# A change to a kernel

A Trainium2 kernel in raw Bass. Each change is traced through the code before it is run; then its result is given, and at the end why.

## The inputs

From the reference program:

~~~python
D_MODEL = 1024
BATCH = 1
SEQ = 256
DEPTH = 1
NSA_HEADS = 8
NSA_KV_GROUPS = 2
NSA_REP = NSA_HEADS // NSA_KV_GROUPS
NSA_DH = 64
CMP_LEN = 32
CMP_STRIDE = 16
CMP_HIDDEN = 256
SLC_BLOCK = 64
SLC_TOP_N = 16
WINDOW = 512
NSA_Q_CHUNK = 64
MLA_HEADS = 8
MLA_Q_RANK = 256
MLA_KV_RANK = 128
MLA_NOPE = 64
MLA_ROPE = 32
MLA_V = 64
MLA_Q_BLOCK = 128
ROPE_THETA = 10000.0
T5_BUCKETS = 32
T5_MAX_DIST = 128
PEER_HEADS = 8
PEER_N_KEYS = 128
PEER_N_EXPERTS = PEER_N_KEYS * PEER_N_KEYS
PEER_KEY_DIM = 128
PEER_TOPK = 16
PEER_TOKEN_CHUNK = 128
NORM_EPS = 1e-6
MASK_VALUE = -1e30
FORCE_BONUS = 1e4
NSA_Q_COLS = NSA_HEADS * NSA_DH
NSA_KV_COLS = 6 * NSA_KV_GROUPS * NSA_DH
NSA_GATE_COLS = 3 * NSA_HEADS
MERGE_GATE_COLS = 2 * D_MODEL
IN_SPLITS = (NSA_Q_COLS, NSA_KV_COLS, NSA_GATE_COLS, MLA_Q_RANK, MLA_KV_RANK, MLA_ROPE, MERGE_GATE_COLS)
IN_COLS = sum(IN_SPLITS)
kernel_name = "hybrid_nsa_mla_peer_layer"
~~~

The reference program's inputs, by name, type and shape:

~~~text
x: float32 [1, 256, 1024]
ln_mix_g: float32 [1, 1024]
w_in: float32 [1, 1024, 3768]
nsa_cmp_pos_k: float32 [1, 32, 64]
nsa_cmp_pos_v: float32 [1, 32, 64]
nsa_cmp_k_w1: float32 [1, 2048, 256]
nsa_cmp_k_w2: float32 [1, 256, 64]
nsa_cmp_v_w1: float32 [1, 2048, 256]
nsa_cmp_v_w2: float32 [1, 256, 64]
mla_q_norm_g: float32 [1, 256]
mla_kv_norm_g: float32 [1, 128]
mla_w_uq: float32 [1, 256, 768]
mla_w_ukv: float32 [1, 128, 1024]
w_branch_nsa: float32 [1, 512, 1024]
w_branch_mla: float32 [1, 512, 1024]
w_out: float32 [1, 1024, 1024]
ln_ffn_g: float32 [1, 1024]
peer_w_query: float32 [1, 1024, 1024]
peer_sub_keys: float32 [1, 8, 2, 128, 64]
peer_u: float32 [1, 16384, 1024]
peer_v: float32 [1, 16384, 1024]
t5_bias: float32 [32, 8]
ln_final_g: float32 [1024]
~~~

## The kernel

This version passes the check below. Parts that the changes do not touch are left out, as marked.

~~~python
import math
from contextlib import ExitStack
import numpy as np
import concourse.bass as bass
from concourse import mybir
P = 128
T = 256
NT = T // P
D = 1024
KT = D // P
H = 8
G = 2
R = H // G
DH = 64
CMP_LEN, CMP_STRIDE, CMP_HID = 32, 16, 256
NC = (T - CMP_LEN) // CMP_STRIDE + 1
NC0 = (P - CMP_LEN) // CMP_STRIDE + 1
LP = CMP_LEN // 2
Q_RANK, KV_RANK, NOPE, ROPE = 256, 128, 64, 32
QK = NOPE + ROPE
BUCKETS, MAX_DIST = 32, 128
NK = 128
TOPK = 16
EPS = 1e-6
MASKED = -1e30
Q_COLS = H * DH
REST = 3 * H + Q_RANK + KV_RANK + ROPE
K0 = Q_COLS
# ... lines 29 to 44 stand in the diff
KH = KT // 2
def build(nc, x, g_fin, w_in, w1k, w1v, w_uq, w_ukv,
          w_bn, w_bm, w_out, w_query, keys_t, u_t, v_t, t5, one_hot, keep_pack, early_pack, out):
    fp32, u32 = mybir.dt.float32, mybir.dt.uint32
# ... lines 49 to 51 left out
    with ctx:
        def sb(name, shape, dt=fp32):
            return ctx.enter_context(nc.sbuf_tensor(name, shape, dt))
        def sem(name):
            return ctx.enter_context(nc.semaphore(name))
        def strided(base, dims):
            return bass.AP(base.tensor, base.offset, [base.ap[0], *dims])
        def bcast(ap, n):
            return ap.unsqueeze(len(ap.shape)).to_broadcast([*ap.shape, n])
        def spread(ap, n):
            return ap.unsqueeze(1).to_broadcast([ap.shape[0], n, *ap.shape[1:]])
        big = sb("big", [P, NK * T])
        keep = sb("keep", [P, KEEP + 16])
        before = ctx.enter_context(ExitStack())
# ... lines 66 to 72 left out
        t5S = early("t5S", [BUCKETS + 1, H])
        work = early("work", [P, 5280])
        early_in = early("early_in", [P, EARLY])
        at = [0]
        def part(base, offset, *dims):
            n = int(np.prod(dims))
            v_ = base[:, offset:offset + n]
            if len(dims) == 2:
                return v_.rearrange("p (a b) -> p a b", b=dims[1])
            if len(dims) == 3:
                return v_.rearrange("p (a b c) -> p a b c", b=dims[1], c=dims[2])
            return v_
        ep = [0]
        def e_(*dims):
            ep[0] += int(np.prod(dims))
            return part(early_in, ep[0] - int(np.prod(dims)), *dims)
        def w_(*dims):
            at[0] += int(np.prod(dims))
            return part(work, at[0] - int(np.prod(dims)), *dims)
        def keep_(n):
            at[0] += n
            return part(keep, at[0] - n, n)
        win = part(big, 0, KT, PART_A)
        wb = part(big, 0, 2, 4, D)
        mgT = part(big, 8192, 2 * KT, T)
        qn = part(big, 12288, NT, H * QK)
        MG = 13824
        mslot = [part(big, MG + s * 2048, KT, 256) for s in range(2)]
        biasM = part(big, 17920, H, T)
        onat = [part(big, 19968 + s * 1024, NT, H * DH) for s in range(2)]
        wuq = part(big, 22016, 2, H * QK)
        wukv = part(big, 22016 + 1536, H * 2 * DH)
        mqT = part(big, 24576, H, T)
        xs = part(big, 24576, NT, D)
        mergedT = part(big, 24576, KT, T)
# ... lines 108 to 114 stand in the diff
        wo = part(area, 0, KT, D)
        wq = part(big, MG, KT, D)
        keysT = part(big, 12288, H, NK)
        qpT = part(big, 8192, H, T)
# ... lines 119 to 132 left out
        yT = part(big, 0, KT, T)
        ynat = part(big, 2048, NT, D)
        sq_fin = part(big, 4096, D)
        gfin = part(big, 8192, D)
        xnT3 = part(xnT, 0, KT, T)
        h3 = part(h, 0, NT, D)
        identS, iotaS, iota16S = keep_(P), keep_(NK), keep_(TOPK)
# ... lines 140 to 146 stand in the diff
        qT = w_(R, T)
        kT = w_(2, T)
        Vn = w_(NT, 2 * P)
        rest = w_(NT, REST)
        E = w_(2, 2, T)
        cT = part(work, at[0] - 2 * 2 * T, 3, T)
        hTk, hTv = w_(2, G * NC), w_(2, H * NC)
        kcT = w_(NC)
        vcs = w_(DH)
        Ec = w_(2, H * NC)
# ... lines 157 to 162 left out
        VB = part(sq, 0, H * DH)
        rot = [part(sq, n * P, H, ROPE // 2) for n in range(4)]
        ohS = part(sq, 0, DIST)[0:BUCKETS + 1, :]
# ... lines 166 to 170 left out
        raw = sb("raw", [P, RING * D])
        hi, lo = sb("hi", [P, 2 * D], f32r), sb("lo", [P, 2 * D], f32r)
# ... lines 173 to 180 left out
        iotaB = sb("iotaB", [P, NK], bf16)
        xh, xl = sb("xh", [P, KT * T], f32r), sb("xl", [P, KT * T], f32r)
        A = [part(A_, s * TB * NK, TB, NK) for s in range(2)]
        B = [[part(b, s * TB * HALF, TB, HALF) for b in B_] for s in range(2)]
# ... lines 185 to 191 stand in the diff
            sem(n) for n in ("w1_in", "w2_in", "wu_in", "wb_in", "wo_in", "wq_in", "keys_in"))
        raw_in = [sem(f"raw_in{n}") for n in range(RING)]
        xh_ready, xl_ready = sem("xh_ready"), sem("xl_ready")
        hi_ready, lo_ready, half_used = sem("hi_ready"), sem("lo_ready"), sem("half_used")
        wh_ready, wl_ready = sem("wh_ready"), sem("wl_ready")
        out_done, gfin_in = sem("out_done"), sem("gfin_in")
        dve_chain, act_chain = sem("dve_chain"), sem("act_chain")
        rev_ps, rev_sb = sem("rev_ps"), sem("rev_sb")
        ssq_ready, ms_ready, root_ready, xs_ready = (sem(n) for n in ("ssq_ready", "ms_ready", "root_ready", "xs_ready"))
        xT_ps, xnT_act, xnT_dve = sem("xT_ps"), sem("xnT_act"), sem("xnT_dve")
        job_done, job_act, job_dve = sem("job_done"), sem("job_act"), sem("job_dve")
        c_ssq, c_ms, c_root, cn_ready, kr_ready, rope_ready = (
            sem(n) for n in ("c_ssq", "c_ms", "c_root", "cn_ready", "kr_ready", "rope_ready"))
        hid_ps, hid_ready, kc_ps, kc_ready, vb_ready = (sem(n) for n in ("hid_ps", "hid_ready", "kc_ps", "kc_ready", "vb_ready"))
        L_done, L_free, max_ready, E_ready = (sem(n) for n in ("L_done", "L_free", "max_ready", "E_ready"))
        cmp_sub, cmp_exp, cmp_ready = sem("cmp_sub"), sem("cmp_exp"), sem("cmp_ready")
# ... lines 208 to 213 stand in the diff
        oT_ps, oT_ready = sem("oT_ps"), sem("oT_ready")
        br_done, br_free, merged_ready = sem("br_done"), sem("br_free"), sem("merged_ready")
        h_ps, h_ready = sem("h_ps"), sem("h_ready")
        qp_done, qp_ready, s_done, s_ready = (sem(n) for n in ("qp_done", "qp_ready", "s_done", "s_ready"))
        best_sub, best_exp, picks_ready, pT_done, pT_ready = (
            sem(n) for n in ("best_sub", "best_exp", "picks_ready", "pT_done", "pT_ready"))
        gelu_done, ab_ready, g_done, w_done = (sem(n) for n in ("gelu_done", "ab_ready", "g_done", "w_done"))
# ... lines 221 to 233 stand in the diff
            return m // 8, m // 4 % 2, m % 4
        def group(n):
            return n if n < 2 else 2 + (n - 2) // 2
        def act_jobs_before(n):
            return sum(j not in DVE_JOBS for j in range(n))
        def dve_jobs_before(n):
            return sum(j in DVE_JOBS for j in range(n))
        def wait_job_evacuated(eng, n):
            if n in DVE_JOBS:
# ... lines 243 to 260 stand in the diff
            sp.dma_start(wukv, w_ukv).then_inc(wu_in, 16)
            def merge_chunk(c):
                if c >= 2:
                    sp.wait_ge(job_done, J_MG + c - 2 + 1)
                lo = MERGE0 + c * 256
                sp.dma_start(mslot[c % 2], w_in_t[:, :, lo:lo + 256]).then_inc(merge_in[c % 2], 16)
            merge_chunk(0)
            merge_chunk(1)
            sp.wait_ge(job_done, J_V + 1)
            sp.dma_start(wb[:, 0], w_bn.rearrange("(k p) c -> p k c", p=P)).then_inc(wb_in, 16)
            sp.dma_start(wb[:, 1], w_bm.rearrange("(k p) c -> p k c", p=P)).then_inc(wb_in, 16)
            sp.wait_ge(hid_ps, 1)
            sp.dma_start(wo, w_out.rearrange("(k p) c -> p k c", p=P)).then_inc(wo_in, 16)
            for c in range(2, 8):
                merge_chunk(c)
            sp.wait_ge(job_done, JOBS)
            sp.dma_start(keysT, keys_t).then_inc(keys_in, 16)
            sp.wait_ge(oT_ps, 4)
            sp.dma_start(wq, w_query.rearrange("(k p) c -> p k c", p=P)).then_inc(wq_in, 16)
            sp.wait_ge(h_ps, 4)
            def load(src, slot, n):
                sp.dma_start(raw[:, slot * D:(slot + 1) * D], src[n]).then_inc(raw_in[slot], 16)
            for s in range(RING):
                load(u_t, s, s)
            with sp.Fori(1, NK // RING) as it:
                for s in range(RING):
                    sp.wait_ge(lo_ready, (it * RING + s - RING + 1) * 2)
                    load(u_t, s, it * RING + s)
            with sp.Fori(0, NK // RING) as it:
                for s in range(RING):
                    sp.wait_ge(lo_ready, (it * RING + s + NK - RING + 1) * 2)
                    load(v_t, s, it * RING + s)
            for i in range(NT):
                sp.wait_ge(out_ready, i + 1)
                sp.dma_start(out[i * P:(i + 1) * P, :], ynat[:, i]).then_inc(out_done, 16)
# ... lines 296 to 303 stand in the diff
            pool.dma_start(biasM, bass.AP(rev_dram, P - 1, [[DIST - 1, P], [P * DIST, H], [1, T]])).then_inc(bias_in, 16)
            with pool.Fori(0, 2 * NK // RING) as it:
                for s in range(RING):
                    for f in range(2):
                        pool.wait_ge(hi_ready, (it * RING + s) * 2 + f + 1)
                        a, b = s * D + f * KH * P, s % 2 * D + f * KH * P
                        nc.gpsimd.tensor_tensor(lo[:, b:b + KH * P], raw[:, a:a + KH * P],
                                                as_f32(hi[:, b:b + KH * P]), ALU.subtract).then_inc(lo_ready, 1)
            pool.wait_ge(half_used, 4 * NK)
# ... lines 313 to 327 stand in the diff
            nc.scalar.activation(rstd[:, 0:NT], ssq[:, 0:NT], ACT.Sqrt).then_inc(root_ready, 1)
            def gained_transposes(first, gain, done):
                act.wait_ge(const_in, CONSTS * 16)
                for q in (0, 2):
                    act.wait_ge(xT_ps, first + q + 1)
                    for m in range(4):
                        k = q % 2 * 4 + m
                        last = nc.scalar.activation(xnT3[:, k, (q // 2) * P:(q // 2 + 1) * P],
# ... lines 336 to 344 stand in the diff
                if n in (J_Q0, J_Q1):
                    last = nc.scalar.copy(qT[:, 2 * n:2 * n + 2], b[:, :].rearrange("p (a t) -> p a t", t=T))
                elif n == J_K:
                    last = nc.scalar.copy(kT, b[:, :].rearrange("p (a t) -> p a t", t=T))
                elif n in (J_R0, J_R1):
                    last = nc.scalar.copy(rest[:, n - J_R0], b[:, 0:REST])
                elif n == J_V:
                    last = nc.scalar.copy(Vn, b[:, :].rearrange("p (i c) -> p i c", i=NT))
                elif n == J_C:
                    for k in range(2):
                        last = nc.scalar.activation(cT[:, k], b[:, k * T:(k + 1) * T], ACT.Copy, scale=qgS[:, k:k + 1])
                elif n == J_CR:
                    nc.scalar.activation(cT[:, 2], b[:, 0:T], ACT.Copy, scale=kvgS[:, 0:1])
                    last = nc.scalar.copy(mkT[NOPE:QK], spread(b[NOPE:QK, T:2 * T], H))
                elif n < J_VM:
                    k = 2 * (n - J_KN)
                    last = nc.scalar.copy(mkT[0:NOPE, k:k + 2], b[0:NOPE, :].rearrange("p (a t) -> p a t", t=T))
                elif n < J_QN:
                    last = nc.scalar.copy(Vm[:, n - J_VM], b[:, :])
                elif n < J_QT:
                    i, half = divmod(n - J_QN, 2)
# ... lines 366 to 374 left out
                if n == J_R1:
                    act.wait_ge(job_act, act_jobs_before(J_R1) + 1)
# ... lines 377 to 381 left out
                    nc.scalar.copy(rstd[:, 2:6], ssq[:, 2:6]).then_inc(c_ssq, 1)
# ... lines 383 to 389 left out
            act.wait_ge(rev_out, 16)
            nc.scalar.activation(hidS, ps[6][0:G * NC, :], ACT.Gelu).then_inc(hid_act, 1)
            for n in range(J_KN, J_QT):
                evacuate(n)
            act.wait_ge(hT_ps, 1)
            for hid in range(2):
                nc.scalar.copy(hTk[:, hid], ps[7][:, hid * 32:hid * 32 + G * NC])
                src = ps[7][:, (2 + hid) * 32:(2 + hid) * 32 + G * NC].rearrange("p (g c) -> p g c", g=G)
                last = nc.scalar.copy(hTv[:, hid].rearrange("p (g r c) -> p g r c", g=G, r=R),
                                      src.unsqueeze(2).to_broadcast([P, G, R, NC]))
            last.then_inc(hid_ready, 1)
            act.wait_ge(kc_ps, 1)
            for g in range(G):
                nc.scalar.copy(kcT[g * DH:(g + 1) * DH, :], ps[6][g * DH:(g + 1) * DH, g * NC:(g + 1) * NC])
            nc.scalar.copy(vcs[0:H * NC, :], ps[6][0:H * NC, 64:64 + DH]).then_inc(kc_ready, 1)
# ... lines 405 to 411 stand in the diff
                    e = Ec[:, n].rearrange("p (h c) -> p h c", c=NC)[:, :, 0:ncv]
                    nc.scalar.activation(e, e, ACT.Exp).then_inc(cmp_exp, 1)
                else:
                    br, i, pr = unit(n)
                    act.wait_ge(max_ready, n - 1)
                    for j in range(2):
                        e = E[:, n % 2, j, 0:(i + 1) * P]
# ... lines 419 to 438 stand in the diff
                    act.wait_ge(job_act, act_jobs_before(JOBS))
                nc.scalar.activation(m, m, ACT.Sigmoid).then_inc(sig_ready, 1)
            act.wait_ge(h_ready, 4)
            for i in range(NT):
                link(nc.scalar.activation(S[:, i].rearrange("p a b -> p (a b)")[:, 0:D], h3[:, i], ACT.Square, accum_out=ssq[:, i:i + 1]))
            nc.scalar.copy(rstd[:, 0:NT], ssq[:, 0:NT]).then_inc(ssq_ready, 1)
            act.wait_ge(ms_ready, 2)
            nc.scalar.activation(rstd[:, 0:NT], ssq[:, 0:NT], ACT.Sqrt).then_inc(root_ready, 1)
            gained_transposes(4, gffn, 2)
            for j in range(4):
                act.wait_ge(qp_done, j + 1)
                nc.scalar.copy(qpT[:, 2 * j:2 * j + 2], ps[j][:, :].rearrange("p (a t) -> p a t", t=T)).then_inc(qp_ready, 1)
            for q in range(2 * 4):
                i, f = divmod(q, 4)
                act.wait_ge(s_done, q + 1)
                nc.scalar.copy(S[:, i, 4 * f:4 * f + 4],
                               ps[(q + 4) % 8][:, :].rearrange("p (a t) -> p a t", t=NK)).then_inc(s_ready, 1)
            nc.scalar.copy(xh[:, :], xnT[:, :]).then_inc(xh_ready, 1)
            def split(c, slot, it, early_=False):
                act.wait_ge(raw_in[slot], (it + 1) * 16)
                for f in range(2):
# ... lines 460 to 462 left out
                    nc.scalar.copy(hi[:, b:b + KH * P], raw[:, a:a + KH * P]).then_inc(hi_ready, 1)
# ... lines 464 to 469 left out
            def split_w(c, s):
                nc.scalar.copy(wh[:, s % 2 * T:(s % 2 + 1) * T], big[:, ds(c * T, T)]).then_inc(wh_ready, 1)
# ... lines 472 to 518 left out
            nc.scalar.copy(rstd[:, 0:4], ssq[:, 0:4]).then_inc(f_ssq, 1)
# ... lines 520 to 522 left out
        def _(dve):
            chain = [0]
            vec = nc.vector
            def link(ins):
                chain[0] += 1
                ins.then_inc(dve_chain, 1)
                dve.wait_ge(dve_chain, chain[0])
            def self_wait(ins, sem_, count):
                ins.then_inc(sem_, 1)
                dve.wait_ge(sem_, count)
            def norm_scale(turn):
                dve.wait_ge(ssq_ready, turn + 1)
                vec.tensor_scalar(ssq[:, 0:NT], rstd[:, 0:NT], 1.0 / D, EPS, ALU.mult, ALU.add).then_inc(ms_ready, 1)
                dve.wait_ge(root_ready, turn + 1)
                link(vec.reciprocal(ssq[:, 0:NT], rstd[:, 0:NT]))
                for i in range(NT):
                    vec.tensor_scalar(xs[:, i], h3[:, i], ssq[:, i:i + 1], None, ALU.mult).then_inc(xs_ready, 1)
            def gained_transposes(first, gain):
                for q in (1, 3):
                    dve.wait_ge(xT_ps, first + q + 1)
                    for m in range(4):
                        k = q % 2 * 4 + m
# ... lines 545 to 551 stand in the diff
            dve.wait_ge(const_in, CONSTS * 16)
            gained_transposes(0, gmix)
# ... lines 554 to 570 stand in the diff
                vec.tensor_scalar(rest[:, i, CQ0:CKV0], rest[:, i, CQ0:CKV0], ssq[:, 2 + i:3 + i], None, ALU.mult)
                last = vec.tensor_scalar(rest[:, i, CKV0:KR0], rest[:, i, CKV0:KR0], ssq[:, 4 + i:5 + i], None, ALU.mult)
            last.then_inc(cn_ready, 1)
            def rotate(x1, x2, c, s, heads, y1, y2):
# ... lines 575 to 580 left out
                return vec.tensor_tensor(y2, t[2], t[3], ALU.add)
            HR = ROPE // 2
            last = rotate(rest[:, :, KR0:KR0 + HR], rest[:, :, KR0 + HR:KR0 + ROPE], cosS, sinS, NT,
                          kpad[:, :, NOPE:NOPE + HR], kpad[:, :, NOPE + HR:QK])
            last.then_inc(kr_ready, 1)
            for i in range(NT):
                dve.wait_ge(job_act, act_jobs_before(J_QN + 2 * i + 1) + 1)
# ... lines 588 to 592 left out
            vec.tensor_tensor(VB[0:H * NC, :].rearrange("p (h d) -> p h d", d=DH), spread(vcs[0:H * NC, :], H),
                              bcast(hmaskS[0:H * NC, :], DH), ALU.mult).then_inc(vb_ready, 1)
            dve.wait_ge(bias_in, 16)
# ... lines 596 to 599 left out
            def combine(gr):
                dve.wait_ge(O_done, gr + 1)
# ... lines 602 to 606 left out
                else:
                    br, i, quad = (gr - 2) // 4, gr // 2 % 2 ^ 1, gr % 2
                    hs, dst = slice(4 * quad, 4 * quad + 4), onat[br // 2]
                    link(vec.reciprocal(sc[:, gr, hs], sums[:, br * 2 + i, hs]))
                    o = (strided(bank[:, quad * DH:quad * DH + 1], [[P, 4], [1, DH]]) if br < 2 else
                         strided(bank[:, 0:1], [[2 * P, 2], [P + DH, 2], [1, DH]]))
                w = sc[:, gr, hs]
                if br < 2:
                    gate = rest[:, i, 0:3 * H].rearrange("p (h b) -> p b h", b=3)
                    link(vec.tensor_tensor(w, w, gate[:, 0 if gr < 2 else br + 1, hs], ALU.mult))
                d = dst[:, i, hs.start * DH:hs.stop * DH]
                nh = hs.stop - hs.start
                if gr < 2 or br == 2:
                    shape = (lambda z: z.rearrange("p (a b d) -> p a b d", b=2, d=DH)) if br == 2 else (
                        lambda z: z.rearrange("p (h d) -> p h d", d=DH))
                    wb_ = bcast(w.rearrange("p (a b) -> p a b", b=2) if br == 2 else w, DH)
                    self_wait(vec.tensor_tensor(shape(d), o, wb_, ALU.mult), O_free, gr + 1)
                else:
# ... lines 625 to 631 stand in the diff
                k0 = CMP_LEN - 1 + (P if n == 0 else 0)
                dve.wait_ge(L_done, n + 1)
                self_wait(vec.scalar_tensor_tensor(
                    e, ps[2 + n][:, 0:H * 16].rearrange("p (h c) -> p h c", c=16)[:, :, 0:ncv], DH ** -0.5,
                    strided(biasM[:, 0, k0:k0 + 1], [[T, H], [CMP_STRIDE, ncv]]), ALU.mult, ALU.add), L_free, n + 1)
                link(vec.tensor_reduce(csum[:, n], e, AX.X, ALU.max))
                vec.tensor_tensor(e, e, bcast(csum[:, n], ncv), ALU.subtract).then_inc(cmp_sub, 1)
                dve.wait_ge(cmp_exp, n + 1)
                link(vec.tensor_tensor(e, e, spread(cmaskS[:, n, 0:ncv], H), ALU.mult))
                link(vec.tensor_reduce(csum[:, n], e, AX.X, ALU.add))
                self_wait(vec.tensor_scalar(csum[:, n], csum[:, n], 1e-30, None, ALU.max), cmp_ready, n + 1)
            for n in range(2, UNITS):
                br, i, pr = unit(n)
# ... lines 645 to 651 left out
                self_wait(vec.scalar_tensor_tensor(e, lg, scale, bias, ALU.mult, ALU.add), L_free, n + 1)
# ... lines 653 to 658 left out
            for c in range(KT):
# ... lines 660 to 665 left out
                self_wait(vec.tensor_tensor(mergedT[:, c], tmp[:, 0:T], tmp[:, T:2 * T], ALU.add), merged_ready, c + 1)
            for q in range(4):
# ... lines 668 to 670 left out
                last = vec.tensor_tensor(hh, hh, ps[q][:, :], ALU.add).then_inc(h_ready, 1)
# ... lines 672 to 676 left out
            for i in range(NT):
# ... lines 678 to 696 left out
                vec.tensor_tensor(best[i], best[i], bcast(gsum, TOPK), ALU.subtract).then_inc(best_sub, 1)
# ... lines 698 to 708 left out
            for i in range(NT):
# ... lines 710 to 712 left out
                self_wait(vec.tensor_tensor(picks[2][:, i].rearrange("p (h k) -> p h k", h=H), best[i], bcast(gsum, TOPK),
# ... lines 714 to 722 left out
            def spread_picks(it, s, half):
# ... lines 724 to 726 left out
                if not (half == 0 and isinstance(it, int) and it == 0 and s == 0):
                    dve.wait_ge(ab_ready, n + half * STEPS)
                vec.tensor_tensor(a, spread(iotaB[:, :], TB), bcast(i1T[:, tok], NK), ALU.is_equal)
                vec.tensor_tensor(b, spread(iotaB[:, half * HALF:(half + 1) * HALF], TB),
                                  bcast(i2T[:, tok], HALF), ALU.is_equal).then_inc(b_marked, 1)
                dve.wait_ge(b_marked, n + (half * STEPS + 1))
# ... lines 733 to 735 left out
            def weigh(it, s, half):
                n = it * UNROLL + s
                w = bigT[:, ds(n * TB, TB), half * HALF:(half + 1) * HALF]
                dve.wait_ge(g_done, n + (half * STEPS + 1))
# ... lines 740 to 780 left out
            link(vec.tensor_tensor(ssq[:, 4:6], strided(rstd[:, 0:1], [[2, NT]]), strided(rstd[:, 1:2], [[2, NT]]), ALU.add))
            vec.tensor_scalar(ssq[:, 4:6], ssq[:, 4:6], 1.0 / D, EPS, ALU.mult, ALU.add).then_inc(f_ms, 1)
# ... lines 783 to 785 left out
            for i in range(NT):
                for f in range(2):
                    c = slice(f * 512, (f + 1) * 512)
# ... lines 789 to 791 left out
        @block.tensor
        def _(pe):
            def mm(o, lhsT, rhs, start=True, stop=True, **kw):
# ... lines 795 to 802 stand in the diff
                    i = q // 2
                    pe.wait_ge(xs_ready, turn * NT + i + 1)
                    for m in range(4):
                        k = q % 2 * 4 + m
# ... lines 807 to 820 stand in the diff
                    pe.wait_ge(win_in[0], 16)
                    for j in range(2):
                        r = 2 * n + j
                        last = project(b[:, j * T:(j + 1) * T],
                                       lambda k: win[:, k, r * P:(r + 1) * P])
                elif n == J_K:
                    pe.wait_ge(win_in[1], 16)
# ... lines 828 to 839 stand in the diff
                            last = mm(b[:, i * T:(i + 1) * T], xnT3[:, k, i * P:(i + 1) * P], win[:, k, V0:REST0],
                                      start=k == 0, stop=k == KT - 1)
                elif n in (J_R0, J_R1):
                    pe.wait_ge(win_in[2], 16)
                    i = n - J_R0
                    for k in range(KT):
                        last = mm(b[:, 0:REST], xnT3[:, k, i * P:(i + 1) * P], win[:, k, REST0:CK0],
                                  start=k == 0, stop=k == KT - 1)
                elif n == J_C:
# ... lines 849 to 853 left out
                elif n == J_CR:
# ... lines 855 to 858 left out
                elif n < J_VM:
                    pe.wait_ge(wu_in, 32)
                    wait_job_evacuated(pe, J_CR)
                    for j in range(2):
                        hd = 2 * (n - J_KN) + j
                        last = mm(b[0:NOPE, j * T:(j + 1) * T], wukv[:, hd * 2 * DH:hd * 2 * DH + NOPE], cT[:, 2])
                elif n < J_QN:
                    i = n - J_VM
# ... lines 867 to 875 stand in the diff
                    i, quad = divmod(n - J_QT, 2)
                    for j in range(4):
                        hd = quad * 4 + j
                        last = transpose(b[0:QK, j * P:(j + 1) * P], qn[:, i, hd * QK:(hd + 1) * QK])
# ... lines 880 to 892 stand in the diff
                              start=l == 0, stop=l == LP - 1)
            last.then_inc(hid_ps, 1)
            for n in range(J_KN, J_VM):
                job(n)
            pe.wait_ge(hid_act, 1)
            for m in range(4):
                last = transpose(ps[7][:, m * 32:m * 32 + G * NC], hidS[:, m * P:(m + 1) * P])
            last.then_inc(hT_ps, 1)
            for n in range(J_VM, J_QT):
                job(n)
            pe.wait_ge(hid_ready, 1)
            for hid in range(2):
                mm(ps[6][:, 0:G * NC], w2kS[:, hid], hTk[:, hid],
                   start=hid == 0, stop=hid == 1)
            for hid in range(2):
                last = mm(ps[6][0:H * NC, 64:64 + DH], hTv[:, hid], w2vS[:, hid], start=hid == 0, stop=hid == 1)
            last.then_inc(kc_ps, 1)
            pe.wait_ge(kc_ready, 1)
            def logits(n):
# ... lines 912 to 914 left out
                if n < 2:
                    for hd in range(H):
                        g, r = divmod(hd, R)
                        rows = slice(g * DH, (g + 1) * DH)
                        last = mm(b[:, hd * 16:hd * 16 + NC], qT[rows, r, n * P:(n + 1) * P], kcT[rows, :])
# ... lines 920 to 922 left out
                else:
                    br, i, pr = unit(n)
                    w = (i + 1) * P
                    for j in range(2):
                        hd = 2 * pr + j
                        o = b[:, j * T:j * T + w]
                        if br < 2:
                            g, r = divmod(hd, R)
                            rows = slice(g * DH, (g + 1) * DH)
                            last = mm(o, qT[rows, r, i * P:(i + 1) * P], kT[rows, br, 0:w])
# ... lines 933 to 938 stand in the diff
                if n < 2:
                    pe.wait_ge(cmp_ready, n + 1)
                    last = transpose(ps[4 + n][0:H * NC, 0:P], Ec[:, n])
                else:
                    br, i, pr = unit(n)
# ... lines 944 to 948 left out
                            last = transpose(ps[4 + n % 2][:, c:c + P], E[:, n % 2, j, k * P:(k + 1) * P])
                last.then_inc(T_done, 1)
                if n + 2 < UNITS:
# ... lines 952 to 959 stand in the diff
                    pe.wait_ge(O_free, gr - 1)
                pe.wait_ge(eT_ready, n + 1)
                b = ps[6 + gr % 2]
                if n < 2:
                    pe.wait_ge(vb_ready, 1)
                    last = mm(b[:, :], eT[n % 2][0:H * NC, 0:P], VB[0:H * NC, :])
                else:
                    for j in range(2):
                        hd = 2 * pr + j
                        for k in range(i + 1):
                            c = (j * (i + 1) + k) * P
                            val = Vn[:, k, br * P:(br + 1) * P] if br < 2 else Vm[:, k, hd // 2 * P:(hd // 2 + 1) * P]
                            last = mm(b[:, hd % 4 * P:(hd % 4 + 1) * P], eT[n % 2][:, c:c + P], val, start=k == 0, stop=k == i)
                last.then_inc(V_done, 1)
# ... lines 974 to 985 stand in the diff
                if c >= 2:
                    pe.wait_ge(br_free, c - 1)
                for m in range(2):
                    last = project(ps[c % 2 + 4][:, m * T:(m + 1) * T], lambda k: wb[:, m, k, c * P:(c + 1) * P], 4,
                                   oT[:, 4 * m:4 * m + 4])
                last.then_inc(br_done, 1)
            pe.wait_ge(wo_in, 16)
            pe.wait_ge(merged_ready, KT)
            for q in range(4):
                i, f = divmod(q, 2)
                for k in range(KT):
                    last = mm(ps[q][:, :], mergedT[:, k, i * P:(i + 1) * P], wo[:, k, f * 512:(f + 1) * 512],
                              start=k == 0, stop=k == KT - 1)
# ... lines 999 to 1010 left out
            for q in range(2 * 4):
# ... lines 1012 to 1014 left out
                for m in range(4):
                    side, hd = divmod(4 * f + m, H)
                    rows = slice(side * DH, (side + 1) * DH)
# ... lines 1018 to 1039 left out
            def pick_weights(it, s, half):
                n = it * UNROLL + s
                pe.wait_ge(ab_ready, n + (half * STEPS + 1))
                if not (half == 0 and isinstance(it, int) and it == 0):
                    pe.wait_ge(w_done, n + (half * STEPS - 1))
# ... lines 1045 to 1099 left out
def constants():
# ... lines 1101 to 1103 left out
    half = BUCKETS // 2
# ... lines 1105 to 1108 left out
    one_hot = (np.arange(BUCKETS + 1)[:, None] == bucket[None, :]).astype(f)
    inv = f(10000.0) ** (-np.arange(0, ROPE, 2, dtype=f) / f(ROPE))
    ang = (np.arange(T, dtype=f)[:, None] * inv[None, :]).astype(f)
    tiles = lambda a: np.ascontiguousarray(a.reshape(NT, P, -1).transpose(1, 0, 2)).astype(f)
    keys, p = np.arange(T), np.arange(P)[:, None]
    causal = np.where(P + p - keys[None, :] >= 0, f(0), f(MASKED)).astype(f)
    ends = np.arange(NC) * CMP_STRIDE + CMP_LEN - 1
    return {
        "ident": np.eye(P, dtype=f),
        "one_hot": one_hot,
        "cos": tiles(np.cos(ang)), "sin": tiles(np.sin(ang)),
        "causal": causal,
        "cmp_mask": tiles((np.arange(T)[:, None] >= ends[None, :]).astype(f)),
        "head_mask": np.concatenate([np.repeat(np.eye(H, dtype=f), NC, axis=0), np.zeros((P - H * NC, H), f)]),
        "iota": np.tile(np.arange(NK, dtype=f), (P, 1)),
        "iota16": np.tile(np.arange(TOPK, dtype=f), (P, 1)),
    }
def kernel(**inputs):
    import concourse.bacc as bacc
# ... lines 1128 to 1142 stand in the diff
    pack = lambda *z: np.concatenate([t.reshape(P, -1) for t in z], axis=1)
    arrays = {
        "x": a["x"].reshape(T, D),
        "g_fin": a["ln_final_g"],
# ... lines 1147 to 1151 left out
        "keys_t": a["peer_sub_keys"][0].transpose(1, 3, 0, 2).reshape(P, H, NK),
        "u_t": a["peer_u"][0].reshape(NK, NK, KT, P).transpose(1, 3, 2, 0).reshape(NK, P, KT * NK),
        "v_t": a["peer_v"][0].reshape(NK, NK, D).transpose(1, 0, 2),
        "t5": np.concatenate([a["t5_bias"], np.full((1, H), MASKED, np.float32)]),
        "one_hot": c["one_hot"],
        "keep_pack": pack(c["ident"], c["iota"], c["iota16"], cols(a["ln_mix_g"][0]), cols(a["ln_ffn_g"][0])),
        "early_pack": pack(pos(a["nsa_cmp_pos_k"][0]), pos(a["nsa_cmp_pos_v"][0]), cols(a["mla_q_norm_g"][0]),
# ... lines 1159 to 1169 left out
~~~

## The check

Each version is built for the chip and then run in the instruction-level simulator with its race detector on. The run must end, and the outputs must be finite and agree with the reference within bounds. A version can fail by a data race, a semaphore race, a deadlock, NaN or inf, wrong values, a read of memory that it has not written, or a refusal by the build. The simulator fills memory that was never written with NaN and refuses most reads of bytes that still belong to an earlier tile.

## Change 1, to the kernel above

~~~diff
--- before.py
+++ after.py
@@ -29,16 +29,15 @@
 V0 = K0 + 2 * P
 REST0 = V0 + 2 * P
 CK0 = REST0 + REST
-CV0 = CK0 + 2 * P
-MERGE0 = CV0 + 2 * P
-PART_A = CV0
+MERGE0 = CK0 + 2 * P
+PART_A = MERGE0
 CQ0, CKV0, KR0 = 3 * H, 3 * H + Q_RANK, 3 * H + Q_RANK + KV_RANK
 DIST = T + P - 1
 RING = 4
 TB = 8
 HALF = NK // 2
 KEEP = P + NK + TOPK + 2 * KT
-EARLY = 2 * LP + 3 + NT * ROPE + NT * NC + H + 2 * P + 2 * DH + T
+EARLY = 4 * LP + 3 + NT * ROPE + NT * NC + H + 2 * P + 2 * DH + T
 STEPS = HALF // 2
 UNROLL = RING // 2
 LOOPS = STEPS // UNROLL
@@ -108,7 +107,6 @@
         mkT = part(big, 26624, H, T)
         Vm = part(big, 28672, NT, H * DH)
         oT = part(big, 29696, 2 * 4, T)
-        wcv = part(big, 29696, KT, 2 * P)
         blkT = part(big, 31744, 2, LP, G * NC)
         tmp = part(big, 31744, H * DH)
         w1 = part(area, 0, 2, LP, CMP_HID)
@@ -140,7 +138,7 @@
         gmix, gffn = keep_(KT), keep_(KT)
         assert at[0] == KEEP
         ssq, rstd = keep_(8), keep_(8)
-        posS, qgS, kvgS, cosS, sinS = e_(2, LP), e_(2), e_(1), e_(NT, ROPE // 2), e_(NT, ROPE // 2)
+        posS, qgS, kvgS, cosS, sinS = e_(4, LP), e_(2), e_(1), e_(NT, ROPE // 2), e_(NT, ROPE // 2)
         cmaskS, hmaskS, w2kS, w2vS, causalS = e_(NT, NC), e_(H), e_(2, P), e_(2, DH), e_(T)
         assert ep[0] == EARLY
         at[0] = 0
@@ -185,7 +183,8 @@
         as_f32 = lambda ap: ap.bitcast(fp32)
         rev_dram = nc.dram_tensor("bias_by_distance", [H, P, DIST], fp32, kind="Internal")
         ps = [ctx.enter_context(nc.psum_tensor(f"ps{n}", [P, 512], fp32)) for n in range(8)]
-        x_in, const_in, t5_in, bias_in, rev_out = (sem(n) for n in ("x_in", "const_in", "t5_in", "bias_in", "rev_out"))
+        x_in = [sem(f"x_in{n}") for n in range(NT)]
+        const_in, t5_in, bias_in, rev_out = (sem(n) for n in ("const_in", "t5_in", "bias_in", "rev_out"))
         win_in = [sem(f"win_in{n}") for n in range(4)]
         merge_in = [sem(f"merge_in{n}") for n in range(2)]
         w1_in, w2_in, wu_in, wb_in, wo_in, wq_in, keys_in = (
@@ -208,6 +207,7 @@
         T_done, eT_ready, V_done, O_done, O_free = (sem(n) for n in ("T_done", "eT_ready", "V_done", "O_done", "O_free"))
         b_marked = sem("b_marked")
         hid_act, hT_ps = sem("hid_act"), sem("hT_ps")
+        onat_ready = sem("onat_ready")
         sig_ready = sem("sig_ready")
         half_logits = sem("half_logits")
         gate_ready = sem("gate_ready")
@@ -221,13 +221,13 @@
         y_act, y_dve, yn_done, f_ssq, f_ms, f_root, out_ready = (
             sem(n) for n in ("y_act", "y_dve", "yn_done", "f_ssq", "f_ms", "f_root", "out_ready"))
         CONSTS = 2
-        (J_Q0, J_Q1, J_K, J_R0, J_R1, J_CK, J_CV, J_V, J_C, J_CR, J_KN) = range(11)
+        (J_Q0, J_Q1, J_K, J_R0, J_R1, J_CK, J_V, J_C, J_CR, J_KN) = range(10)
         J_VM = J_KN + 4
         J_QN = J_VM + 2
         J_QT = J_QN + 4
         J_MG = J_QT + 4
         JOBS = J_MG + 8
-        DVE_JOBS = (J_CK, J_CV)
+        DVE_JOBS = (J_CK,)
         UNITS = 2 + 3 * NT * H // 2
         def unit(n):
             m = n - 2
@@ -243,18 +243,22 @@
                 eng.wait_ge(job_dve, dve_jobs_before(n) + 1)
             else:
                 eng.wait_ge(job_act, act_jobs_before(n) + 1)
-        def fill_jobs(n):
+        def fill_job(n):
             if n < 4:
-                return [J_QT + n]
-            return [J_MG + n - 4] if n < 12 else []
+                return J_QT + n, None
+            return (J_MG + (n - 4) // 2, n % 2) if n < 20 else (None, None)
         block = ctx.enter_context(nc.Block())
         @block.sync
         def _(sp):
             w_in_t = w_in.rearrange("(k p) c -> p k c", p=P)
-            sp.dma_start(h3, x.rearrange("(i p) d -> p i d", p=P)).then_inc(x_in, 16)
+            for i in range(NT):
+                sp.dma_start(h3[:, i], x[i * P:(i + 1) * P]).then_inc(x_in[i], 16)
+            sp.dma_start(keep[:, 0:KEEP], keep_pack).then_inc(const_in, 16)
+            sp.dma_start(t5S[:, :], t5).then_inc(t5_in, 16)
+            sp.dma_start(ohS, one_hot).then_inc(t5_in, 16)
+            sp.dma_start(early_in[:, :], early_pack).then_inc(const_in, 16)
             for n, (a, b) in enumerate(((0, K0), (K0, REST0), (REST0, PART_A))):
                 sp.dma_start(win[:, :, a:b], w_in_t[:, :, a:b]).then_inc(win_in[n], 16)
-            sp.dma_start(wcv, w_in_t[:, :, CV0:MERGE0]).then_inc(win_in[3], 16)
             sp.dma_start(w1[:, 0], w1k.rearrange("(k p) c -> p k c", p=P)).then_inc(w1_in, 16)
             sp.dma_start(w1[:, 1], w1v.rearrange("(k p) c -> p k c", p=P)).then_inc(w1_in, 16)
             sp.dma_start(wuq, w_uq.rearrange("(k p) c -> p k c", p=P)).then_inc(wu_in, 16)
@@ -296,8 +300,6 @@
             sp.wait_ge(out_done, NT * 16)
         @block.gpsimd
         def _(pool):
-            pool.dma_start(t5S[:, :], t5).then_inc(t5_in, 16)
-            pool.dma_start(ohS, one_hot).then_inc(t5_in, 16)
             pool.wait_ge(rev_sb, 1)
             pool.dma_start(rev_dram.ap(), spread(revS, P)).then_inc(rev_out, 16)
             pool.wait_ge(rev_out, 16)
@@ -313,15 +315,13 @@
             pool.dma_start(gfin, g_fin.partition_broadcast(P)).then_inc(gfin_in, 16)
         @block.scalar
         def _(act):
-            act.dma_start(keep[:, 0:KEEP], keep_pack).then_inc(const_in, 16)
-            act.dma_start(early_in[:, :], early_pack).then_inc(const_in, 16)
             chain = [0]
             def link(ins):
                 chain[0] += 1
                 ins.then_inc(act_chain, 1)
                 act.wait_ge(act_chain, chain[0])
-            act.wait_ge(x_in, 16)
-            for i in range(NT):
+            for i in range(NT):
+                act.wait_ge(x_in[i], 16)
                 link(nc.scalar.activation(xs[:, i], h3[:, i], ACT.Square, accum_out=ssq[:, i:i + 1]))
             nc.scalar.copy(rstd[:, 0:NT], ssq[:, 0:NT]).then_inc(ssq_ready, 1)
             act.wait_ge(ms_ready, 1)
@@ -336,9 +336,9 @@
                                                     ps[2 + q][:, m * P:(m + 1) * P], ACT.Copy,
                                                     scale=gain[:, k:k + 1])
                     last.then_inc(xnT_act, 1)
+            gained_transposes(0, gmix, 0)
             act.wait_ge(rev_ps, 1)
             nc.scalar.copy(revS, ps[6][0:H, 0:DIST]).then_inc(rev_sb, 1)
-            gained_transposes(0, gmix, 0)
             def evacuate(n):
                 b = ps[n % 2]
                 act.wait_ge(job_done, n + 1)
@@ -405,7 +405,7 @@
             for i in range(NT):
                 last = nc.scalar.activation(rest[:, i, 0:3 * H], rest[:, i, 0:3 * H], ACT.Exp, scale=-1.0)
             last.then_inc(gate_ready, 1)
-            for n in range(UNITS):
+            def exponentials(n):
                 if n < 2:
                     act.wait_ge(cmp_sub, n + 1)
                     ncv = NC0 if n == 0 else NC
@@ -419,20 +419,29 @@
                         last = nc.scalar.activation(e, e, ACT.Exp, bias=nmx[:, n - 2, j:j + 1],
                                                     accum_out=sums[:, br * 2 + i, 2 * pr + j:2 * pr + j + 1])
                     last.then_inc(E_ready, 1)
+            def output_transposes(q):
+                act.wait_ge(oT_ps, q + 1)
+                nc.scalar.copy(oT[:, (q // 2) * 4:(q // 2) * 4 + 4, (q % 2) * P:(q % 2 + 1) * P],
+                               ps[q][:, :].rearrange("p (a t) -> p a t", t=P)).then_inc(oT_ready, 1)
+            exponentials(0)
+            for n in range(UNITS):
                 act.wait_ge(T_done, n + 1)
                 if n >= 2:
                     act.wait_ge(V_done, n - 1)
                 if n < 2:
                     nc.scalar.copy(eT[n % 2][0:H * NC, 0:P], ps[4 + n % 2][0:H * NC, 0:P]).then_inc(eT_ready, 1)
                 else:
-                    w = 2 * (i + 1) * P
+                    w = 2 * (unit(n)[1] + 1) * P
                     nc.scalar.copy(eT[n % 2][:, 0:w], ps[4 + n % 2][:, 0:w]).then_inc(eT_ready, 1)
-                for j in fill_jobs(n):
+                if n + 1 < UNITS:
+                    exponentials(n + 1)
+                j, half = fill_job(n)
+                if half != 0 and j is not None:
                     evacuate(j)
-            for q in range(4):
-                act.wait_ge(oT_ps, q + 1)
-                nc.scalar.copy(oT[:, (q // 2) * 4:(q // 2) * 4 + 4, (q % 2) * P:(q % 2 + 1) * P],
-                               ps[q][:, :].rearrange("p (a t) -> p a t", t=P)).then_inc(oT_ready, 1)
+                if n in (22, 23):
+                    output_transposes(n - 22)
+            output_transposes(2)
+            output_transposes(3)
             for c in range(KT):
                 m = strided(mgT[:, c, 0:1], [[KT * T, 2], [1, T]])
                 if c == 0:
@@ -545,7 +554,8 @@
                         last = vec.tensor_scalar(xnT3[:, k, (q // 2) * P:(q // 2 + 1) * P],
                                                  ps[2 + q][:, m * P:(m + 1) * P], gain[:, k:k + 1], None, ALU.mult)
                     last.then_inc(xnT_dve, 1)
-            dve.wait_ge(x_in, 16)
+            dve.wait_ge(x_in[0], 16)
+            dve.wait_ge(x_in[1], 16)
             norm_scale(0)
             vec.memset(kpad, 0.0)
             vec.memset(Ec, 0.0)
@@ -554,17 +564,17 @@
             dve.wait_ge(c_ssq, 1)
             vec.tensor_scalar(ssq[:, 2:4], rstd[:, 2:4], 1.0 / Q_RANK, EPS, ALU.mult, ALU.add)
             vec.tensor_scalar(ssq[:, 4:6], rstd[:, 4:6], 1.0 / KV_RANK, EPS, ALU.mult, ALU.add).then_inc(c_ms, 1)
-            for n, jb in enumerate(DVE_JOBS):
-                dve.wait_ge(job_done, jb + 1)
+            dve.wait_ge(job_done, J_CK + 1)
+            for kv in range(2):
                 for par in range(2):
-                    rows = slice(par * DH, (par + 1) * DH)
                     for g in range(G):
-                        o = g * T + par
+                        o = kv * T + par
+                        rows = slice(g * DH, (g + 1) * DH)
                         last = vec.tensor_tensor(
-                            blkT[rows, n, :, g * NC:(g + 1) * NC],
-                            strided(ps[jb % 2][rows, o:o + 1], [[2, LP], [CMP_STRIDE, NC]]),
-                            bcast(posS[rows, n], NC), ALU.add)
-                last.then_inc(job_dve, 1)
+                            blkT[par * DH:(par + 1) * DH, kv, :, g * NC:(g + 1) * NC],
+                            strided(ps[J_CK % 2][rows, o:o + 1], [[2, LP], [CMP_STRIDE, NC]]),
+                            bcast(posS[rows, 2 * kv + par], NC), ALU.add)
+            last.then_inc(job_dve, 1)
             dve.wait_ge(c_root, 1)
             link(vec.reciprocal(ssq[:, 2:6], rstd[:, 2:6]))
             for i in range(NT):
@@ -625,7 +635,7 @@
                     t = tmp[:, 0:nh * DH]
                     self_wait(vec.tensor_tensor(t.rearrange("p (h d) -> p h d", d=DH), o, bcast(w, DH), ALU.mult),
                               O_free, gr + 1)
-                    link(vec.tensor_tensor(d, d, t, ALU.add))
+                    self_wait(vec.tensor_tensor(d, d, t, ALU.add), onat_ready, gr - 1)
             for n in range(2):
                 ncv = NC0 if n == 0 else NC
                 e = Ec[:, n].rearrange("p (h c) -> p h c", c=NC)[:, :, 0:ncv]
@@ -795,8 +805,6 @@
                 return nc.tensor.matmul(o, lhsT, rhs, start=start, stop=stop, **kw)
             def transpose(o, a):
                 return nc.tensor.transpose(o, a, identS[0:a.shape[0], 0:a.shape[0]])
-            pe.wait_ge(t5_in, 32)
-            mm(ps[6][0:H, 0:DIST], t5S[:, :], ohS).then_inc(rev_ps, 1)
             def transpose_xs(turn):
                 pe.wait_ge(const_in, CONSTS * 16)
                 for q in range(4):
@@ -807,14 +815,16 @@
                         last = transpose(ps[2 + q][:, m * P:(m + 1) * P], xs[:, i, k * P:(k + 1) * P])
                     last.then_inc(xT_ps, 1)
             transpose_xs(0)
+            pe.wait_ge(t5_in, 32)
+            mm(ps[6][0:H, 0:DIST], t5S[:, :], ohS).then_inc(rev_ps, 1)
             pe.wait_ge(xnT_act, 2)
             pe.wait_ge(xnT_dve, 2)
             def project(o, weight, n=KT, rhs=xnT3):
                 for k in range(n):
                     last = mm(o, weight(k), rhs[:, k], start=k == 0, stop=k == n - 1)
                 return last
-            def job(n):
-                if n >= 2:
+            def job(n, half=None):
+                if n >= 2 and half != 1:
                     wait_job_evacuated(pe, n - 2)
                 b = ps[n % 2]
                 if n in (J_Q0, J_Q1):
@@ -828,12 +838,10 @@
                     for j in range(2):
                         c = K0 + j * P
                         last = project(b[:, j * T:(j + 1) * T], lambda k: win[:, k, c:c + P])
-                elif n in (J_CK, J_CV):
-                    pe.wait_ge(win_in[2 + n - J_CK], 16)
-                    src, lo = (win, CK0) if n == J_CK else (wcv, 0)
-                    for g in range(G):
-                        c = lo + g * P
-                        last = project(b[:, g * T:(g + 1) * T], lambda k: src[:, k, c:c + P])
+                elif n == J_CK:
+                    for kv in range(2):
+                        c = CK0 + kv * P
+                        last = project(b[:, kv * T:(kv + 1) * T], lambda k: win[:, k, c:c + P])
                 elif n == J_V:
                     for i in range(NT):
                         for k in range(KT):
@@ -867,9 +875,9 @@
                     last = mm(b[:, :].rearrange("p (h d) -> p h d", d=DH), cT[:, 2, i * P:(i + 1) * P],
                               wukv.rearrange("p (h c) -> p h c", c=2 * DH)[:, :, NOPE:2 * DH])
                 elif n < J_QT:
-                    i, half = divmod(n - J_QN, 2)
+                    i, f = divmod(n - J_QN, 2)
                     for k in range(2):
-                        last = mm(b[:, 0:384], cT[:, k, i * P:(i + 1) * P], wuq[:, k, half * 384:(half + 1) * 384],
+                        last = mm(b[:, 0:384], cT[:, k, i * P:(i + 1) * P], wuq[:, k, f * 384:(f + 1) * 384],
                                   start=k == 0, stop=k == 1)
                 elif n < J_MG:
                     pe.wait_ge(rope_ready, NT)
@@ -880,13 +888,13 @@
                 else:
                     c = n - J_MG
                     pe.wait_ge(merge_in[c % 2], 16 * (c // 2 + 1))
-                    for j in range(2):
-                        last = project(b[:, j * T:(j + 1) * T], lambda k: mslot[c % 2][:, k, j * P:(j + 1) * P])
-                last.then_inc(job_done, 1)
+                    last = project(b[:, half * T:(half + 1) * T], lambda k: mslot[c % 2][:, k, half * P:(half + 1) * P])
+                if half != 0:
+                    last.then_inc(job_done, 1)
             for n in range(J_KN):
                 job(n)
             pe.wait_ge(w1_in, 32)
-            pe.wait_ge(job_dve, 2)
+            pe.wait_ge(job_dve, 1)
             for kv in range(2):
                 for l in range(LP):
                     last = mm(ps[6][0:G * NC, kv * CMP_HID:(kv + 1) * CMP_HID], blkT[:, kv, l], w1[:, kv, l],
@@ -933,6 +941,10 @@
                         else:
                             last = mm(o, mqT[0:QK, hd, i * P:(i + 1) * P], mkT[0:QK, hd, 0:w])
                 last.then_inc(L_done, 1)
+            def transpose_outputs(q):
+                for m in range(4):
+                    last = transpose(ps[q][:, m * P:(m + 1) * P], onat[q // 2][:, q % 2, m * P:(m + 1) * P])
+                last.then_inc(oT_ps, 1)
             logits(0)
             logits(1)
             for n in range(UNITS):
@@ -952,8 +964,14 @@
                     if unit(n + 2)[0] == 2:
                         wait_job_evacuated(pe, J_QT + 3)
                     logits(n + 2)
-                for j in fill_jobs(n):
-                    job(j)
+                j, half = fill_job(n)
+                if j is not None:
+                    job(j, half)
+                if n == 22:
+                    pe.wait_ge(onat_ready, 8)
+                    wait_job_evacuated(pe, JOBS - 1)
+                if n in (22, 23):
+                    transpose_outputs(n - 22)
                 gr = group(n)
                 first = n < 2 or n % 2 == 0
                 if first and gr >= 2:
@@ -974,12 +992,9 @@
                 if n < 2 or n % 2:
                     pe.wait_ge(V_done, n + 1)
                     pe.sem_inc(O_done, 1)
-            pe.wait_ge(O_free, 14)
-            wait_job_evacuated(pe, JOBS - 1)
-            for q in range(4):
-                for m in range(4):
-                    last = transpose(ps[q][:, m * P:(m + 1) * P], onat[q // 2][:, q % 2, m * P:(m + 1) * P])
-                last.then_inc(oT_ps, 1)
+            for q in (2, 3):
+                pe.wait_ge(O_free, 12 if q == 2 else 14)
+                transpose_outputs(q)
             pe.wait_ge(oT_ready, 4)
             pe.wait_ge(wb_in, 32)
             for c in range(KT):
@@ -1128,15 +1143,14 @@
     from concourse.bass_utils import run_bass_kernel_spmd
     a = {k: np.asarray(val) for k, val in inputs.items()}
     cols = lambda g: g.reshape(-1, P).T
-    pos = lambda g: g.reshape(LP, 2 * DH).T
+    pos = lambda g: np.concatenate([g.reshape(LP, 2, DH).transpose(2, 1, 0)] * G)
     w = a["w_in"][0]
     kv = w[:, Q_COLS:Q_COLS + 6 * P].reshape(D, 6, G, DH)
-    twice = lambda z: np.stack([z, z], axis=2).reshape(D, 2 * P)
     end = Q_COLS + 6 * P
     w_in = np.concatenate([
         w[:, :Q_COLS].reshape(D, G, R, DH).transpose(0, 2, 1, 3).reshape(D, Q_COLS),
         kv[:, 2].reshape(D, P), kv[:, 4].reshape(D, P), kv[:, 3].reshape(D, P), kv[:, 5].reshape(D, P),
-        w[:, end:end + REST], twice(kv[:, 0]), twice(kv[:, 1]), w[:, end + REST:]], axis=1)
+        w[:, end:end + REST], kv[:, 0].reshape(D, P), kv[:, 1].reshape(D, P), w[:, end + REST:]], axis=1)
     w2k = a["nsa_cmp_k_w2"][0]
     c = constants()
     rows = lambda z: z.reshape(2, P, -1).transpose(1, 0, 2)
~~~

### Trace

**Step 1, the hunks in order.**
1. PART_A becomes MERGE0 and EARLY gains 2·LP.
2. `wcv` (big 29696) is dropped.
3. `posS` becomes (4, LP).
4. `x_in` becomes two semaphores.
5. `onat_ready` is added.
6. The job numbers lose J_CV, and DVE_JOBS holds one job.
7. `fill_job` returns (job, half).
8. SP takes over the const, t5 and one-hot loads. Pool and ACT lose them.
9. ACT takes each x half separately, and the `revS` copy moves behind `gained_transposes`.
10. The ACT unit loop is skewed: `exponentials(n + 1)` follows the eT copy, and two oT copies move inside the loop.
11. DVE waits for both x halves.
12. DVE fills `blkT` from one job, with input rows g and output rows par.
13. The onat add now signals `onat_ready`.
14. PE runs the rev matmul after the transposes. J_CK covers k and v, and merge jobs are halved.
15. PE waits for `job_dve` 1, and transposes q=0,1 move to n=22,23.
16. The host changes `pos` and drops `twice`.

**Step 2, does the window fit?** REST = 24+256+128+32 = 440. CK0 = 512+512+440 = 1464 and MERGE0 = 1720. The old PART_A was 1464+256 = 1720 too. `win` takes 8·1720 = 13760 columns, below MG = 13824. The third DMA, `(REST0, PART_A)`, brings both compressed projections. J_R0 waits for `win_in[2]` before J_CK (job 5) on the same PE stream, so J_CK needs no wait of its own. `win_in[3]` has no printed user left. `early_in` grows by 128 bytes per partition, which is small.

**Step 3, are the blkT values right?** Host column order `kv[:, 0].reshape(D, P)` is g·64+d, so J_CK puts row g·64+d, column kv·256+t in bank 5%2 = 1. DVE reads rows g·64.. from kv·256+par, with steps 2 (LP=16) and 16 (NC=15), which gives t = 2l+par+16c. The largest is 1+30+224 = 255. The result goes to `blkT[par * DH:..., kv, l, g*NC+c]`. The old layout held par·64+d in rows, since each group's columns were doubled, so the target is the same. `pos` gives [d, par, l] repeated for the two groups, 32 columns per kind. Index `2 * kv + par` selects kind, then parity, so the values match.

**Step 4, is that operation legal?** Its inputs start together at partition 0 or 64, one in PSUM and one in SBUF. The output may start at the other half, as for g=0, par=1. The Trainium skill's Vector page tracks input and output start quadrants separately and restricts only pairs of SBUF inputs for the hang. There is one SBUF input here, so that rule is not met. The output is SBUF fp32. The skill states no ban on a shifted output, and its model of held instructions treats separate output quadrants as normal. A little doubt stays on a builder check.

**Step 5, numbering.** Jobs are R1=4, CK=5, V=6, C=7, CR=8, KN=9, VM=13, QN=15, QT=19, MG=23, JOBS=31. J_C writes bank 1 and waits for job 5 through `job_dve` ≥ 1. J_V waits for job 4 on ACT. DVE raises `job_dve` once, after the last of eight writes, and PE needs 1 before the hidden matmuls. The c_ms increment precedes DVE's wait for job_done 6, so ACT's norm is not held by it. SP loads `wb` over `win` at job_done 7, after J_V, the last printed user of `win`.

**Step 6, start-up.** `const_in` and `t5_in` each receive two DMAs and are waited for at 32, so partial counts cannot pass. ACT's `gained_transposes` needs xT_ps 1 and 3, which PE raises without rev. PE then issues rev and waits for xnT_act 2. ACT next meets rev_ps. No cycle exists. Can the hidden matmul hit ps[6] while ACT still copies `revS`? The copy precedes every evacuation on ACT's FIFO, and PE waits for later `job_act` values before that matmul. `ohS` lies in `sq`; the rotations come after job results that PE produced behind rev. The definition of `revS` is left out.

**Step 7, the merge halves.** n=4 gives (23, 0), n=5 gives (23, 1), n=19 gives (30, 1). n=0..3 gives None as half, which increments and evacuates. Half 0 waits for job n−2; job 25 at n=8 needs 23, evacuated by ACT at n=5. Half 1's start clears the bank's bits but leaves half 0's finished data, by the skill's PSUM page. Only half 1 raises job_done, so the total is 23+8 = 31 and SP's `JOBS` wait and slot reloads hold. Nothing else writes bank 0 or 1 between the halves: logits use 2 and 3, E transposes 4 and 5, values 6 and 7.

**Step 8, can the skewed ACT loop lock?** At n=0 ACT runs exp 0, waits for T_done 1, copies eT, then exp 1 on cmp_sub 2. DVE reaches that after cmp_exp 1. Middle, n=10: exp 11 needs max_ready 10, whose logits(11) PE issued in trip 9. V(10) needs eT(10), copied before exp 11, and `O_free` 5. If DVE combines an earlier group first, PE can finish it. At n=25 no further exponentials are called. `w` now takes `unit(n)[1]`, the current unit, not n+1. eT[n%2] is guarded by V_done n−1. `sums` and `nmx` columns are distinct per unit. DVE's refill of E sits in left-out lines, but ACT keeps exp n+1 behind copy n and only moves it ahead of the evacuation of the fill job, with max_ready still before it.

**Step 9, early output transposes.** `onat_ready` counts gr−1: gr=2 gives 1, gr=9 gives 8. Groups 2..9 all take the else branch and groups 0, 1 and 10..13 do not, so the self-waits meet their exact values. At n=22 PE waits for 8, meaning combine(9), from units 16 and 17. The following value matmul needs O_free 11, i.e. combine(10), in any case. So no new dependency on a later unit arises. Job 30 is evacuated at ACT's n=19, freeing ps[0] and ps[1].

ACT at n=22 copies eT, runs exp 23, then waits for oT_ps 1, which PE raises before V(22). Trip 23 is alike, and E_ready for 23 was already given. `oT` spans 29696..31744, between `Vm` and `tmp`; no printed live buffer overlaps it. q=2 reads onat[1] row block 0, written by groups 10 and 11, so O_free 12 is exact; q=3 takes 14. ps[2] and ps[3] were drained before units 24 and 25 became ready.

**Step 10, later reuse.** `wq` overwrites onat and biasM after oT_ps 4, which still follows O_free 14. `keysT` falls on dead `qn` after job 31. h matmuls into ps[0..3] follow oT_ready 4.

**Step 11, weighing.** No fault was found. The riskiest new access is PE's read of onat[0] at n=22 while DVE still combines. It is closed by `pe.wait_ge(onat_ready, 8)`. Residual risk lies in the partition-shifted DVE write and the left-out aliases. The forecast is a pass.

Verdict before the run: it passes the check (chance of passing: 86 in 100).

### Result

The version passed the check.

## Why change 1 passed

A near version deadlocked:

~~~text
DeadlockException: Deadlock detected!
simulate(): machine quiescent with 59 timeline(s) still parked — deadlock:
  core 0 I-1320: parked on SemWait { wait: SyncWait { sync_type: semaphore, id: 144, ant_name: Some("job_act"), wait_mode: sem_ge_imm, wait_value: Some(16), wait_reg: None }, receive_overhead_ns: 7 }
  core 0 I-224: parked on SemWait { wait: SyncWait { sync_type: semaphore, id: 125, ant_name: Some("hi_ready"), wait_mode: sem_ge_reg, wait_value: None, wait_reg: Some("Pool_tmp_221") }, receive_overhead_ns: 35 }
[cut]
~~~

From that version to this one:

~~~diff
--- before.py
+++ after.py
@@ -876,7 +876,7 @@
                               wukv.rearrange("p (h c) -> p h c", c=2 * DH)[:, :, NOPE:2 * DH])
                 elif n < J_QT:
-                    i, half = divmod(n - J_QN, 2)
+                    i, f = divmod(n - J_QN, 2)
                     for k in range(2):
-                        last = mm(b[:, 0:384], cT[:, k, i * P:(i + 1) * P], wuq[:, k, half * 384:(half + 1) * 384],
+                        last = mm(b[:, 0:384], cT[:, k, i * P:(i + 1) * P], wuq[:, k, f * 384:(f + 1) * 384],
                                   start=k == 0, stop=k == 1)
                 elif n < J_MG:
~~~

The place that could most easily break is `job(n, half=None)`. The new parameter decides the increment: `if half != 0:` guards `last.then_inc(job_done, 1)`. The branch for jobs 15 to 18 used to bind its own `half`. Here it reads `i, f = divmod(n - J_QN, 2)`, so `half` stays None and each of those jobs still increments.

The near version kept `i, half = divmod(n - J_QN, 2)`. For jobs 15 and 17 this sets `half` to 0 and drops their increments. Jobs 0 to 14 bring `job_done` to 15, and job 16 brings it to 16. ACT takes that 16 for job 15 and raises `job_act` to 15, since job 5 is DVE's. Job 17 passes its wait of 15 and adds nothing. Job 18 waits for job 16 to be evacuated, which is `job_act` 16. ACT cannot supply it, because `evacuate(16)` needs `job_done` 17.

The message shows a `job_act` wait for 16, as computed. The message names no engine for I-1320. Two printed waits stick at this value: PE's before job 18, and DVE's `dve.wait_ge(job_act, act_jobs_before(J_QN + 2 * i + 1) + 1)` at i = 0. Both need `evacuate(16)`, so both follow from the lost increments. The rule that decides comes from the code: rebinding a parameter inside a branch changes every later test of it.

The trace in hindsight. The forecast was right. The deciding point was never examined: Step 1 omits the rename to `f`. Step 7 says "Only half 1 raises job_done, so the total is 23+8 = 31". The sum is right, but it takes for granted that jobs 15 and 17 still increment, which `f` ensures.

Step 10 has "after job 31": the last job is 30, and 31 is the `job_done` count.

The pass settles, for the build and the simulator, Step 4's doubt about the shifted DVE output. Steps 6, 8 and 9 rested in part on left-out lines (`revS`, the refill of E, the draining of ps[2] and ps[3]). No failure appeared there in this run. Behaviour on a chip is not run.

To carry over. When a function gains a parameter that gates a semaphore increment, search its whole body for any branch that rebinds that name, and count the increments of each such call.
